# A change to a kernel

A Trainium2 kernel in Tile. Each change is traced through the code before it is run; then its result is given, and at the end why.

## The reference

~~~python
import jax
import jax.numpy as jnp
from jax import lax
import numpy as np
D_MODEL = 2048
BATCH = 1
SEQ = 512
DEPTH = 1
D_MIX = D_MODEL
D_RWKV = D_MIX // 2
RWKV_HEAD = 64
RWKV_HEADS = D_RWKV // RWKV_HEAD
D_POOL = D_MIX - D_RWKV
POOL_WINDOWS = (2, 4, 8, 16)
N_POOL_GROUPS = len(POOL_WINDOWS)
POOL_GROUP = D_POOL // N_POOL_GROUPS
DECAY_LORA = max(32, int(round(1.8 * D_RWKV ** 0.5 / 32)) * 32)
AAA_LORA = max(32, int(round(1.8 * D_RWKV ** 0.5 / 32)) * 32)
GATE_LORA = max(32, int(round(0.6 * D_RWKV ** 0.8 / 32)) * 32)
RWKV_SPLITS = (D_RWKV, 2 * D_RWKV, 3 * D_RWKV, 3 * D_RWKV + DECAY_LORA, 3 * D_RWKV + DECAY_LORA + AAA_LORA)
N_RWKV_COLS = 3 * D_RWKV + DECAY_LORA + AAA_LORA + GATE_LORA
D_IN = N_RWKV_COLS + D_POOL
D_FF = ((8 * D_MODEL // 3 + 255) // 256) * 256
CONV_WIDTH = 3
N_MOD = 6
RMS_EPS = 1e-6
GN_EPS = 64e-5
L2_EPS = 1e-12
kernel_name = 'hymba_rwkv7_pool_convffn_adaln'
def _rmsnorm(x, g):
    xf = x.astype(jnp.float32)
    y = xf * lax.rsqrt(jnp.mean(xf * xf, axis=-1, keepdims=True) + RMS_EPS)
    return (y * g.astype(jnp.float32)).astype(x.dtype)
def _token_shift(z):
    return jnp.pad(z, ((0, 0), (1, 0), (0, 0)))[:, :-1]
def _wkv7_scan(r, w, k, v, a, b):
    B, T, H, N = r.shape
    def step(S, inp):
        r_t, w_t, k_t, v_t, a_t, b_t = inp
        sa = jnp.einsum('bhvk,bhk->bhv', S, a_t)
        S = S * w_t[:, :, None, :] + sa[..., None] * b_t[:, :, None, :] + v_t[..., None] * k_t[:, :, None, :]
        y = jnp.einsum('bhvk,bhk->bhv', S, r_t)
        return S, y
    xs = (jnp.moveaxis(r, 1, 0), jnp.moveaxis(w, 1, 0), jnp.moveaxis(k, 1, 0),
          jnp.moveaxis(v, 1, 0), jnp.moveaxis(a, 1, 0), jnp.moveaxis(b, 1, 0))
    S0 = jnp.zeros((B, H, N, N), jnp.float32)
    _, ys = lax.scan(step, S0, xs)
    return jnp.moveaxis(ys, 0, 1)
def _rwkv7_mixer(p, mu, w0, w2, a0, a2, g2, k_k, k_a, r_k, ln_w, ln_b):
    B, T, _ = p.shape
    f32 = jnp.float32
    p = p + mu * (_token_shift(p) - p)
    r, k, v, xw, xa, xg = jnp.split(p, list(RWKV_SPLITS), axis=-1)
    w = -jax.nn.softplus(-(w0 + jnp.tanh(xw) @ w2)) - 0.5
    a = jax.nn.sigmoid(a0 + xa @ a2)
    g = jax.nn.sigmoid(xg) @ g2
    def heads(z):
        return z.reshape(B, T, RWKV_HEADS, RWKV_HEAD)
    kk = heads(k * k_k).astype(f32)
    kk = kk / jnp.maximum(jnp.sqrt(jnp.sum(kk * kk, axis=-1, keepdims=True)), L2_EPS)
    k = k * (1.0 + (a - 1.0) * k_a)
    r_h, k_h, v_h, a_h = heads(r), heads(k), heads(v), heads(a)
    decay = jnp.exp(-jnp.exp(heads(w).astype(f32)))
    y = _wkv7_scan(r_h.astype(f32), decay, k_h.astype(f32), v_h.astype(f32),
                   -kk, kk * a_h.astype(f32))
    mean = jnp.mean(y, axis=-1, keepdims=True)
    var = jnp.mean(jnp.square(y - mean), axis=-1, keepdims=True)
    y = ((y - mean) * lax.rsqrt(var + GN_EPS)).reshape(B, T, D_RWKV)
    y = (y * ln_w.astype(f32) + ln_b.astype(f32)).astype(p.dtype)
    bonus = jnp.sum(r_h * k_h * r_k, axis=-1, keepdims=True) * v_h
    return (y + bonus.reshape(B, T, D_RWKV)) * g
def _pool_mixer(u, pool_w, pool_b, pool_scale):
    B, T, _ = u.shape
    uf = u.astype(jnp.float32).reshape(B, T, N_POOL_GROUPS, POOL_GROUP)
    cs = jnp.cumsum(uf, axis=1)
    pos = jnp.arange(1, T + 1, dtype=jnp.float32)
    outs = []
    for gi, win in enumerate(POOL_WINDOWS):
        c_g = cs[:, :, gi]
        lag = jnp.pad(c_g, ((0, 0), (win, 0), (0, 0)))[:, :T]
        mean = (c_g - lag) / jnp.minimum(pos, win)[None, :, None]
        outs.append(mean - uf[:, :, gi])
    z = jnp.stack(outs, axis=2).astype(u.dtype)
    z = jnp.einsum('btgc,gcd->btgd', z, pool_w) + pool_b
    return z.reshape(B, T, D_POOL) * pool_scale
def _conv_ffn(h, w_up, conv_w, conv_b, w_down):
    T = h.shape[1]
    u = h @ w_up
    up = jnp.pad(u, ((0, 0), (CONV_WIDTH - 1, 0), (0, 0)))
    y = conv_b
    for j in range(CONV_WIDTH):
        y = y + conv_w[j] * up[:, j:j + T]
    val, gate = jnp.split(y, 2, axis=-1)
    return (jax.nn.silu(gate) * val) @ w_down
def setup_inputs(seed: int = 0) -> dict:
    key = jax.random.key(seed)
    ks = jax.random.split(key, 27)
    L = DEPTH
    def nrm(k, shape, scale):
        return jax.random.normal(k, shape, jnp.float32) * scale
    ratio = jnp.arange(D_RWKV, dtype=jnp.float32) / (D_RWKV - 1)
    w0 = (-7.0 + 5.0 * ratio ** 0.85 + 0.5)[None, :] + nrm(ks[5], (L, D_RWKV), 0.1)
    return {
        'x': nrm(ks[0], (BATCH, SEQ, D_MODEL), 1.0),
        'c': nrm(ks[1], (BATCH, D_MODEL), 1.0),
        'w_ada': nrm(ks[2], (L, D_MODEL, N_MOD * D_MODEL), D_MODEL ** -0.5),
        'b_ada': nrm(ks[3], (L, N_MOD * D_MODEL), 0.01),
        'norm1_g': 1.0 + nrm(ks[4], (L, D_MODEL), 0.05),
        'w_in': nrm(ks[6], (L, D_MODEL, D_IN), D_MODEL ** -0.5),
        'mu_shift': jax.random.uniform(ks[7], (L, N_RWKV_COLS), jnp.float32),
        'w0': w0,
        'w2': nrm(ks[8], (L, DECAY_LORA, D_RWKV), 0.5 * DECAY_LORA ** -0.5),
        'a0': nrm(ks[9], (L, D_RWKV), 0.1),
        'a2': nrm(ks[10], (L, AAA_LORA, D_RWKV), AAA_LORA ** -0.5),
        'g2': nrm(ks[11], (L, GATE_LORA, D_RWKV), GATE_LORA ** -0.5),
        'k_k': 0.85 + nrm(ks[12], (L, D_RWKV), 0.05),
        'k_a': 1.0 + nrm(ks[13], (L, D_RWKV), 0.05),
        'r_k': nrm(ks[14], (L, RWKV_HEADS, RWKV_HEAD), 0.1),
        'ln_x_w': 1.0 + nrm(ks[15], (L, D_RWKV), 0.05),
        'ln_x_b': nrm(ks[16], (L, D_RWKV), 0.01),
        'pool_w': nrm(ks[17], (L, N_POOL_GROUPS, POOL_GROUP, POOL_GROUP), POOL_GROUP ** -0.5),
        'pool_b': nrm(ks[18], (L, N_POOL_GROUPS, POOL_GROUP), 0.01),
        'pool_scale': 1.0 + nrm(ks[19], (L, D_POOL), 0.05),
        'w_out': nrm(ks[20], (L, D_MIX, D_MODEL), D_MIX ** -0.5),
        'norm2_g': 1.0 + nrm(ks[21], (L, D_MODEL), 0.05),
        'w_up': nrm(ks[22], (L, D_MODEL, 2 * D_FF), D_MODEL ** -0.5),
        'conv_w': nrm(ks[23], (L, CONV_WIDTH, 2 * D_FF), CONV_WIDTH ** -0.5),
        'conv_b': nrm(ks[24], (L, 2 * D_FF), 0.01),
        'w_down': nrm(ks[25], (L, D_FF, D_MODEL), D_FF ** -0.5),
        'norm_f_g': 1.0 + nrm(ks[26], (D_MODEL,), 0.05),
    }
def reference(x, c, w_ada, b_ada, norm1_g, w_in, mu_shift, w0, w2, a0, a2, g2,
              k_k, k_a, r_k, ln_x_w, ln_x_b, pool_w, pool_b, pool_scale, w_out,
              norm2_g, w_up, conv_w, conv_b, w_down, norm_f_g):
    c_act = jax.nn.silu(c)
    for l in range(DEPTH):
        mod = c_act @ w_ada[l] + b_ada[l]
        sh1, sc1, gt1, sh2, sc2, gt2 = jnp.split(mod[:, None, :], N_MOD, axis=-1)
        h = _rmsnorm(x, norm1_g[l]) * (1.0 + sc1) + sh1
        p = h @ w_in[l]
        y_rwkv = _rwkv7_mixer(p[..., :N_RWKV_COLS], mu_shift[l], w0[l], w2[l], a0[l], a2[l],
                              g2[l], k_k[l], k_a[l], r_k[l], ln_x_w[l], ln_x_b[l])
        y_pool = _pool_mixer(p[..., N_RWKV_COLS:], pool_w[l], pool_b[l], pool_scale[l])
        mix = jnp.concatenate([y_rwkv, y_pool], axis=-1) @ w_out[l]
        x = x + gt1 * mix
        h = _rmsnorm(x, norm2_g[l]) * (1.0 + sc2) + sh2
        x = x + gt2 * _conv_ffn(h, w_up[l], conv_w[l], conv_b[l], w_down[l])
    return _rmsnorm(x, norm_f_g)
_drawn_inputs = setup_inputs
def setup_inputs(seed=0):
    import zlib
    import numpy as np
    out = dict(_drawn_inputs(seed))
    spreads = {}
    factors = {'b_ada': 3.512,
     'w2': 2.745,
     'a0': 5.366,
     'ln_x_w': 4.883,
     'ln_x_b': 46.041,
     'pool_b': 8.0,
     'pool_scale': 2.686,
     'conv_b': 8.0}
    for name, (base, spread) in spreads.items():
        noise = np.random.default_rng([zlib.crc32(name.encode()), seed]).standard_normal(out[name].shape)
        drawn = base * np.exp(spread * noise) if base else spread * noise
        out[name] = jnp.asarray(drawn.astype(out[name].dtype))
    for name, factor in factors.items():
        out[name] = (out[name] * factor).astype(out[name].dtype)
    return out
~~~

## The kernel

This version passes the check below. Parts that the changes do not touch are left out, as marked.

~~~python
from contextlib import ExitStack
import numpy as np
import concourse.bass as bass
import concourse.tile as tile
from concourse import mybir
from concourse._compat import with_exitstack
F32 = mybir.dt.float32
F32R = mybir.dt.float32r
BF16 = mybir.dt.bfloat16
AF = mybir.ActivationFunctionType
ALU = mybir.AluOpType
PSUM = bass.MemoryType.PSUM
P = 128
T = 512
D = 2048
KT = D // P
# ... lines 17 to 22 stand in the diff
COLS = {}
_n = 0
for _name, _w in (
    ("b_ada", 96), ("n1", 16), ("n2", 16), ("nf", 16), ("mu", 27), ("w0", 8), ("a0", 8),
    ("kk", 8), ("ka", 8), ("rk", 8), ("lnw", 8), ("lnb", 8), ("pb", 8), ("psc", 8),
# ... lines 28 to 37 left out
def block_kernel(ctx, tc, a, out, stop=None, dbg=None):
    nc = tc.nc
    V, S, G, PE = nc.vector, nc.scalar, nc.gpsimd, nc.tensor
    cp = ctx.enter_context(tc.tile_pool(name="const", bufs=1))
    actp = ctx.enter_context(tc.tile_pool(name="act", bufs=1))
    wp = ctx.enter_context(tc.tile_pool(name="wts", bufs=2))
    vec = cp.tile([P, NCOL], F32, tag="vec", name="vec")
    nc.sync.dma_start(vec, a["vec"][:, :])
# ... lines 46 to 62 stand in the diff
        return vec[:, COLS[name] + lo : COLS[name] + hi]
    eps = cp.tile([P, 3], F32, tag="eps", name="eps")
    nc.gpsimd.memset(eps[:, 0:1], 1e-6)
    nc.gpsimd.memset(eps[:, 1:2], 64e-5)
    nc.gpsimd.memset(eps[:, 2:3], 0.0)
    drv = cp.tile([P, 27 + 8 + 8], F32, tag="drv", name="drv")
    V.tensor_scalar(drv[:, 0:27], cols("mu", 0, 27), -1.0, 1.0, op0=ALU.mult, op1=ALU.add)
    V.tensor_scalar(drv[:, 27:35], cols("ka", 0, 8), -1.0, 1.0, op0=ALU.mult, op1=ALU.add)
    V.tensor_mul(drv[:, 35:43], cols("pb", 0, 8), cols("psc", 0, 8))
    mod = cp.tile([P, 96], F32, tag="mod", name="mod")
    gsc1 = cp.tile([P, KT], F32, tag="gsc1", name="gsc1")
# ... lines 74 to 91 stand in the diff
        lo = actp.tile([P, T], F32R, tag=f"al{k}", name=f"al{k}")
        V.tensor_tensor(lo, src, hi[:, :].bitcast(F32), op=ALU.subtract)
        return hi, lo
    def rms_scale(pool, pss):
        std = pool.tile([P, T], F32, tag="std", name="std", bufs=1)
        S.activation(std, pss, AF.Sqrt, bias=eps[:, 0:1], scale=1.0 / D)
        rstd = pool.tile([P, T], F32, tag="rstd", name="rstd", bufs=1)
        V.reciprocal(rstd, std)
        return rstd
    mixd = [tc.dram_tile([P, T], F32, name=f"mixd{i}") for i in range(16)]
    first = {}
    p0ctx = ExitStack()
# ... lines 104 to 110 stand in the diff
            xt = p0.tile([P, 2, T], F32, tag=f"x{i}", name=f"x{i}")
            nc.sync.dma_start(xt, a["xT"][:, 2 * i : 2 * i + 2, :])
            xs += [xt[:, 0, :], xt[:, 1, :]]
        with tc.tile_pool(name="ps00", bufs=1, space=PSUM) as ps00:
            pst = ps00.tile([P, T], F32, tag="st", name="pst")
            for k in range(KT):
                sq = p0.tile([P, T], F32, tag="sq", name="sq", bufs=2)
# ... lines 118 to 121 left out
        ps0 = ps0ctx.enter_context(tc.tile_pool(name="ps0", bufs=1, space=PSUM))
        pf = [ps0.tile([P, T], F32, tag=f"pf{i}", name=f"pf{i}") for i in range(8)]
        H = []
        for k in range(KT):
            for part in (1, 0):
                j = part * 16 + k
                wa = p0.tile([P, D], F32, tag="wa", name="wa", bufs=4)
                nc.sync.dma_start(wa, a["ada1"][j, :, :])
                jk = p0.tile([P, D], BF16, tag="jk", name="jk", bufs=1)
                V.scalar_tensor_tensor(jk, wa, 1.0, cb, op0=ALU.mult, op1=ALU.mult,
                                       accum_out=mod[:, j : j + 1])
            V.scalar_tensor_tensor(gsc1[:, k : k + 1], mod[:, 16 + k : 17 + k], b1p[:, k : k + 1],
                                   col("n1", k), op0=ALU.add, op1=ALU.mult)
            V.tensor_add(mod[:, k : k + 1], mod[:, k : k + 1], col("b_ada", k))
            V.tensor_mul(xs[k], xs[k], rstd)
# ... lines 137 to 146 stand in the diff
        if True:
            def shift(ps, m, dst):
                S.activation(dst, ps, AF.Copy, scale=drv[:, m : m + 1])
# ... lines 150 to 156 stand in the diff
            xg1 = ra.tile([P, T], F32, tag="xg1", name="xg1")
            shift(pf[1], 25, xg1)
            S.activation(xg1, xg1, AF.Sigmoid)
# ... lines 160 to 171 stand in the diff
            ps0ctx.close()
    def pool_group(gi):
        win = WINS[gi]
        zs = []
        for i in range(2):
            cur = upad[i]
            lo = 1
# ... lines 179 to 185 stand in the diff
                lo += step
                nb += 1
            z = ring("z")
            V.scalar_tensor_tensor(z, cur[:, 16:], 1.0 / win, upad[i][:, 16:], op0=ALU.mult, op1=ALU.subtract)
            V.tensor_mul(z[:, 0:win], cur[:, 16 : 16 + win], prec[:, 0:win])
# ... lines 191 to 247 stand in the diff
        cs = ra.tile([P, NC, 129], F32, tag="sg", name="cs", bufs=2)
        V.tensor_tensor_scan(cs[:, :, :].rearrange("p c t -> p (c t)"), scanm[:, :, :].rearrange("p c t -> p (c t)"),
                             sg[:, :, :].rearrange("p c t -> p (c t)"), 0.0, op0=ALU.mult, op1=ALU.add)
        mid = ra.tile([P, NC, 1], F32, tag="mid", name="mid", bufs=2)
        V.tensor_copy(mid, cs[:, :, 64:65])
        V.tensor_sub(cs, cs, mid[:, :, :].to_broadcast([P, NC, 129]))
        ep = ra.tile([P, NC, 129], F32, tag="ep", name="ep")
# ... lines 255 to 318 stand in the diff
        for s in range(14, -1, -1):
            n = 15 - s
            pv = prod[:, 0 : n * n].rearrange("p (j t) -> p j t", j=n)
            V.tensor_tensor(
                pv,
                nl[:, s : s + 1, s + 1 : 16].to_broadcast([64, n, n]),
                xyl[:, 1, s + 1 : 16, s + 1 : 16].rearrange("p t j -> p j t"),
                op=ALU.mult,
# ... lines 327 to 404 stand in the diff
                    if c:
                        V.scalar_tensor_tensor(o, pc[HS[h], 256:320], f[HS[h]], sf[HS[h], HS[h]], op0=ALU.mult, op1=ALU.add)
# ... lines 407 to 480 stand in the diff
        if acc is None:
            acc = rb.tile([P, T], F32, tag="acc", name="acc")
            S.activation(acc, src, AF.Square)
        else:
# ... lines 485 to 487 left out
        return acc
    acc = None
    for fg in range(4):
        pss = [psb() for _ in range(4)]
# ... lines 492 to 510 stand in the diff
    H = []
    for k in range(KT):
        t = rb.tile([P, T], F32, tag="t0", name="h2", bufs=2)
        V.tensor_mul(t, x2[k], rstd)
        S.activation(t, t, AF.Identity, bias=mod[:, 48 + k : 49 + k], scale=gsc2[:, k : k + 1])
        H.append(split_act(k, t))
    if stop == "B":
# ... lines 518 to 529 stand in the diff
        S.activation(y, ps, AF.Identity, bias=col("cb", j), scale=col("cw", 176 + j))
        V.scalar_tensor_tensor(y[:, 1:T], ps[:, 0 : T - 1], col("cw", 88 + j), y[:, 1:T], op0=ALU.mult, op1=ALU.add)
        V.scalar_tensor_tensor(y[:, 2:T], ps[:, 0 : T - 2], col("cw", j), y[:, 2:T], op0=ALU.mult, op1=ALU.add)
        return y
    j0 = 0
    acc = None
    for gi, gn in enumerate(GROUPS):
        A = []
        for jj in range(gn):
# ... lines 539 to 541 left out
            S.activation(yg, yg, AF.Silu)
            V.tensor_mul(yv, yv, yg)
            hi = rb.tile([P, T], F32R, tag=f"fh{jj}", name="fh")
            S.copy(hi, yv)
# ... lines 546 to 558 stand in the diff
        j0 += gn
    pst = psb()
    PE.matmul(pst, ones, acc, start=True, stop=True)
    rstd = rms_scale(rb, pst)
# ... lines 563 to 565 left out
def pack(x, c, w_ada, b_ada, norm1_g, w_in, mu_shift, w0, w2, a0, a2, g2, k_k, k_a, r_k, ln_x_w, ln_x_b,
         pool_w, pool_b, pool_scale, w_out, norm2_g, w_up, conv_w, conv_b, w_down, norm_f_g):
    f = np.float32
    A = lambda t: np.asarray(t, f)
    C = np.ascontiguousarray
# ... lines 571 to 582 left out
    put("lnw", ln_x_w[0]); put("lnb", ln_x_b[0]); put("pb", A(pool_b[0]).reshape(-1)); put("psc", pool_scale[0])
    put("cw", A(conv_w[0]).reshape(-1)); put("cb", conv_b[0])
    o["vec"] = vec
    o["c"] = A(c)
# ... lines 587 to 593 stand in the diff
        for i, n in enumerate("rkv"):
            starts[f"{n}{p}"] = i * 1024 + p * P
        starts[f"u{p}"] = 3360 + p * P
    blk = np.zeros((35, KT, P, P), f)
# ... lines 598 to 605 left out
    o["wout"] = ftiles(A(w_out[0]))
    wu = A(w_up[0]).reshape(D, 2, NF, P).transpose(0, 2, 1, 3).reshape(D, 88 * P)
    o["wup"] = ftiles(wu)
    o["wdn"] = ftiles(A(w_down[0]))
    lora = np.zeros((NP, P, 3, P), f)
# ... lines 611 to 617 left out
    eye = np.eye(P, dtype=f)
    bo = (i[:, None] // 64 == i[None] // 64).astype(f)
    o["cmat"] = C(np.stack([eye, bo, bo / f(64), eye - bo / f(64), np.ones((P, P), f)], 1))
    lt = (i[:, None] < i[None]).astype(f)
    le = (i[:, None] <= i[None]).astype(f)
    o["mask4"] = C(np.stack([lt, le, lt, le], 1))
    ml = np.zeros((P, 2, 64), f)
    tt, ss = (i % 64)[:, None], np.arange(64)[None]
    for n, kb in enumerate((4, 5)):
        ml[:, n] = ((tt >> kb) % 2 == 1) & ((ss >> kb) == (tt >> kb) - 1)
    o["mlev"] = ml
    o["lanei"] = C(np.broadcast_to(np.eye(16, dtype=f), (64, 16, 16)))
    o["prec"] = C(np.broadcast_to(1.0 / np.arange(1, 17, dtype=f), (P, 16)))
    return o
def kernel(**inputs):
    import concourse.bacc as bacc
# ... lines 634 to 646 left out
~~~

## The check

Each version is built for the chip and then run in the instruction-level simulator with its race detector on. The run must end, and the outputs must be finite and agree with the reference within bounds. A version can fail by a data race, a semaphore race, a deadlock, NaN or inf, wrong values, a read of memory that it has not written, or a refusal by the build. The simulator fills memory that was never written with NaN and refuses most reads of bytes that still belong to an earlier tile. Tile gives a tile its slot at its first write; tiles of one tag take their slots in the order in which the code first writes them, while other ready work may be reordered; a deadlock over slots is found when the kernel is built. The race detector takes semaphore waits and drains, with what follows from them, as order. Queue order serves between TensorE's matmuls and transposes, except in the row-tile case below; on another engine it does not order a compute instruction's write after an earlier compute instruction's read, whatever the distance. It also counts as data races, when nothing orders them, two engines on one PSUM bank and 32-partition quadrant, reads included; two matmuls from different row tiles of one tiling mode into one bank and quadrant; and two Pool instructions in which different Q7 cores both read or both write the same 16 partitions, the cores being counted from each operand's start partition. A wait on an engine's compute instruction covers its earlier compute instructions. Most reads of SBUF or PSUM bytes last written under another tensor's name are refused, padding included.

## Change 1, to the kernel above

~~~diff
--- before.py
+++ after.py
@@ -17,6 +17,7 @@
 NF = 44
 NP = 8
 NC = 4
+WC = 512
 Q = float(np.exp(-0.5))
 WINS = (2, 4, 8, 16)
 GROUPS = (8, 8, 8, 8, 8, 4)
@@ -46,17 +47,17 @@
     cmat = cp.tile([P, 5, P], F32, tag="cmat", name="cmat")
     nc.sync.dma_start(cmat, a["cmat"][:, :, :])
     ident, bones, bmean, cent, ones = (cmat[:, i, :] for i in range(5))
-    mask4 = cp.tile([P, 4, P], F32, tag="mask4", name="mask4")
-    nc.gpsimd.dma_start(mask4, a["mask4"][:, :, :])
+    masks = cp.tile([P, 4, P], F32, tag="masks", name="masks")
+    nc.sync.dma_start(masks, a["mask4"][:, :, :])
     mlev = cp.tile([P, 2, 64], F32, tag="mlev", name="mlev")
-    nc.gpsimd.dma_start(mlev, a["mlev"][:, :, :])
+    nc.sync.dma_start(mlev, a["mlev"][:, :, :])
     scanm = cp.tile([P, NC, 129], F32, tag="scanm", name="scanm")
     nc.gpsimd.memset(scanm, 1.0)
     nc.gpsimd.memset(scanm[:, :, 0:1], 0.0)
     lanei = cp.tile([64, 16, 16], F32, tag="lanei", name="lanei")
-    nc.gpsimd.dma_start(lanei, a["lanei"][:, :, :])
+    nc.sync.dma_start(lanei, a["lanei"][:, :, :])
     prec = cp.tile([P, 16], F32, tag="prec", name="prec")
-    nc.gpsimd.dma_start(prec, a["prec"][:, :])
+    nc.sync.dma_start(prec, a["prec"][:, :])
     def col(name, i):
         return vec[:, COLS[name] + i : COLS[name] + i + 1]
     def cols(name, lo, hi):
@@ -74,18 +75,26 @@
     gsc2 = cp.tile([P, KT], F32, tag="gsc2", name="gsc2")
     b1p = cp.tile([P, KT], F32, tag="b1p", name="b1p")
     V.tensor_scalar_add(b1p, cols("b_ada", 16, 32), 1.0)
-    def split_weights(src, n):
-        raw = wp.tile([P, 1024], F32, tag="wraw", name="wraw", bufs=3)
-        nc.sync.dma_start(raw[:, :n], src)
-        hi = wp.tile([P, 1024], F32R, tag="whi", name="whi")
-        S.copy(hi[:, :n], raw[:, :n])
-        lo = wp.tile([P, 1024], F32R, tag="wlo", name="wlo")
-        V.tensor_tensor(lo[:, :n], raw[:, :n], hi[:, :n].bitcast(F32), op=ALU.subtract)
+    def split_weights(src):
+        raw = wp.tile([P, WC], F32, tag="wraw", name="wraw", bufs=4)
+        nc.sync.dma_start(raw, src)
+        hi = wp.tile([P, WC], F32R, tag="whi", name="whi", bufs=3)
+        S.copy(hi, raw)
+        lo = wp.tile([P, WC], F32R, tag="wlo", name="wlo", bufs=3)
+        V.tensor_tensor(lo, raw, hi[:, :].bitcast(F32), op=ALU.subtract)
         return hi, lo
     def mm3(ps, wh, wl, xh, xl, start, stop):
         PE.matmul(ps, wh, xh, start=start, stop=False)
         PE.matmul(ps, wh, xl, start=False, stop=False)
         PE.matmul(ps, wl, xh, start=False, stop=stop)
+    def project(ps, src, acts, start=True, stop=True):
+        n = len(acts)
+        for k0 in range(0, n, WC // P):
+            wh, wl = split_weights(src[:, k0 * P : k0 * P + WC])
+            for kk in range(WC // P):
+                k = k0 + kk
+                sl = slice(kk * P, (kk + 1) * P)
+                mm3(ps, wh[:, sl], wl[:, sl], *acts[k], start=start and k == 0, stop=stop and k == n - 1)
     def split_act(k, src):
         hi = actp.tile([P, T], F32R, tag=f"ah{k}", name=f"ah{k}")
         S.copy(hi, src)
@@ -104,7 +113,7 @@
     p0 = p0ctx.enter_context(tc.tile_pool(name="p0", bufs=1))
     if True:
         cb = p0.tile([P, D], F32, tag="cb", name="cb")
-        nc.gpsimd.dma_start(cb, a["c"][0:1, :].partition_broadcast(P))
+        nc.sync.dma_start(cb, a["c"][0:1, :].partition_broadcast(P))
         S.activation(cb, cb, AF.Silu)
         xs = []
         for i in range(8):
@@ -137,10 +146,11 @@
             h = p0.tile([P, T], F32, tag="h", name="h", bufs=2)
             S.activation(h, xs[k], AF.Identity, bias=mod[:, k : k + 1], scale=gsc1[:, k : k + 1])
             H.append(split_act(k, h))
-            wh, wl = split_weights(a["win0"][k, :, :], 1024)
-            for i in range(8):
-                sl = slice(i * P, (i + 1) * P)
-                mm3(pf[i], wh[:, sl], wl[:, sl], *H[k], start=k == 0, stop=k == KT - 1)
+            for i0 in range(0, 8, WC // P):
+                wh, wl = split_weights(a["win0"][k, :, i0 * P : i0 * P + WC])
+                for ii in range(WC // P):
+                    sl = slice(ii * P, (ii + 1) * P)
+                    mm3(pf[i0 + ii], wh[:, sl], wl[:, sl], *H[k], start=k == 0, stop=k == KT - 1)
         p0ctx.close()
         actx = ExitStack()
         ra = actx.enter_context(tc.tile_pool(name="ra", bufs=1))
@@ -150,7 +160,9 @@
                 V.scalar_tensor_tensor(dst[:, 1:T], ps[:, 0 : T - 1], col("mu", m), dst[:, 1:T],
                                        op0=ALU.mult, op1=ALU.add)
             def ring(name):
-                return ra.tile([P, T], F32, tag="ring", name=name, bufs=9)
+                return ring16(name)[:, 16:]
+            def ring16(name):
+                return ra.tile([P, 16 + T], F32, tag="ring", name=name, bufs=7)
             xwa = ra.tile([P, T], F32, tag="xwa", name="xwa")
             shift(pf[0], 24, xwa)
             S.activation(xwa[0:64, :], xwa[0:64, :], AF.Tanh)
@@ -160,12 +172,14 @@
             xg2 = ra.tile([P, T], F32, tag="xg2", name="xg2")
             shift(pf[2], 26, xg2)
             S.activation(xg2, xg2, AF.Sigmoid)
-            rkv = []
+            def vtile(name):
+                return ra.tile([P, T], F32, tag="v", name=name, bufs=2)
+            rkv0 = []
             for i, m in ((3, 0), (4, 8), (5, 16)):
-                t = ring("rkv")
+                t = vtile("v") if i == 5 else ring("rkv")
                 shift(pf[i], m, t)
-                rkv.append(t)
-            upad = [ra.tile([P, 16 + T], F32, tag=f"upad{i}", name=f"upad{i}") for i in range(2)]
+                rkv0.append(t)
+            upad = [ring16("upad") for i in range(2)]
             for i in range(2):
                 nc.gpsimd.memset(upad[i][:, 0:16], 0.0)
                 S.copy(upad[i][:, 16:], pf[6 + i])
@@ -179,7 +193,7 @@
             step = 1
             nb = 0
             while step < win:
-                nxt = ra.tile([P, 16 + T], F32, tag=f"sw{nb % 2}", name="sw")
+                nxt = ring16("sw")
                 V.tensor_add(nxt[:, lo:], cur[:, lo:], cur[:, lo - step : 16 + T - step])
                 cur = nxt
                 step *= 2
@@ -191,57 +205,71 @@
             V.tensor_sub(z[:, 0:win], z[:, 0:win], upad[i][:, 16 : 16 + win])
             zs.append(z)
         pw = ra.tile([P, 2, 256], F32, tag="pw", name="pw")
-        nc.gpsimd.dma_start(pw, a["poolw"][gi, :, :, :])
+        nc.sync.dma_start(pw, a["poolw"][gi, :, :, :])
         for d in range(2):
-            ps = rwtile()
+            ps = atile()
             for i in range(2):
                 PE.matmul(ps, pw[:, i, d * P : (d + 1) * P], zs[i], start=i == 0, stop=i == 1)
             j = gi * 2 + d
             mx = ring("mxp")
             S.activation(mx, ps, AF.Identity, bias=drv[:, 35 + j : 36 + j], scale=col("psc", j))
-            nc.gpsimd.dma_start(mixd[8 + j], mx)
+            nc.sync.dma_start(mixd[8 + j], mx)
     psctx = ExitStack()
     psa = psctx.enter_context(tc.tile_pool(name="psa", bufs=1, space=PSUM))
     def mmtile():
         return psa.tile([P, T], F32, tag="mm", name="mm", bufs=2)
-    def rwtile():
-        return psa.tile([P, T], F32, tag="rw", name="rw", bufs=2)
+    def atile():
+        return psa.tile([P, T], F32, tag="pa", name="pa", bufs=2)
+    def btile():
+        return psa.tile([P, T], F32, tag="pb", name="pb", bufs=2)
+    def ctile(tag):
+        return psa.tile([P, T], F32, tag=tag, name=tag)
     def win_tile(fi):
         ps = mmtile()
-        for half in range(2):
-            wh, wl = split_weights(a["win1"][fi - 8, :, half * 1024 : (half + 1) * 1024], 1024)
-            for kk in range(8):
-                k = half * 8 + kk
-                sl = slice(kk * P, (kk + 1) * P)
-                mm3(ps, wh[:, sl], wl[:, sl], *H[k], start=k == 0, stop=k == KT - 1)
+        project(ps, a["win1"][fi - 8, :, :], H)
         return ps
     sbd = [ra.tile([P, P], F32, tag=f"sbd{i}", name=f"sbd{i}") for i in range(2)]
     for t in sbd:
-        nc.gpsimd.memset(t, 0.0)
+        G.memset(t, 0.0)
+    xy = ra.tile([P, 2, 8, 64], F32, tag="xy", name="xy")
+    G.memset(xy, 0.0)
+    dxz = [tc.dram_tile([32, 2, 32, 32], F32, name=f"dxz{i}") for i in range(2)]
+    for i in range(2):
+        nc.sync.dma_start(dxz[i][:, :, :, :].rearrange("l w i j -> (l w i j)").rearrange("(p n) -> p n", p=P),
+                          xy[:, :, :, 0:32])
     cq = [None]
-    modq = ra.tile([P, 4, 64], F32, tag="modq", name="modq")
-    def ada_rest(n0, n1):
+    modq = ra.tile([P, 4, 16], F32, tag="modq", name="modq")
+    def ada_gate1(n0, n1):
         for n in range(n0, n1):
-            kq, j = divmod(n, 64)
+            kq, j = divmod(n, 16)
             if j == 0:
                 cq[0] = ra.tile([P, T], F32, tag="cq", name="cq")
-                nc.gpsimd.dma_start(cq[0], a["c"][0:1, kq * T : (kq + 1) * T].partition_broadcast(P))
+                nc.sync.dma_start(cq[0], a["c"][0:1, kq * T : (kq + 1) * T].partition_broadcast(P))
                 S.activation(cq[0], cq[0], AF.Silu)
-            wa = ra.tile([P, T], F32, tag="war", name="war", bufs=3)
-            nc.gpsimd.dma_start(wa, a["ada2"][kq, j, :, :])
+            wa = ra.tile([P, T], F32, tag="war", name="war", bufs=2)
+            nc.sync.dma_start(wa, a["ada2"][kq, j, :, :])
             jk = ra.tile([P, T], BF16, tag="jkr", name="jkr")
             V.scalar_tensor_tensor(jk, wa, 1.0, cq[0], op0=ALU.mult, op1=ALU.mult,
                                    accum_out=modq[:, kq, j : j + 1])
-    def pair(p, rkv):
+    HS = (slice(0, 64), slice(64, 128))
+    BS = tuple(slice(32 * b, 32 * b + 32) for b in range(4))
+    def ch(t):
+        return t[:, :].rearrange("p (c t) -> p c t", c=NC)
+    def r8(t, n=64):
+        return t[:, 0 : 8 * n].rearrange("p (s j) -> p s j", s=8)
+    class Pair:
+        pass
+    def stage_a(p, rkv):
+        q = Pair()
         r, k, v = rkv
-        lw = ra.tile([P, 3, P], F32, tag="lw", name="lw", bufs=2)
-        nc.gpsimd.dma_start(lw, a["lora"][p, :, :, :])
-        psw = rwtile()
+        lw = q.lw = ra.tile([P, 3, P], F32, tag="lw", name="lw", bufs=2)
+        nc.sync.dma_start(lw, a["lora"][p, :, :, :])
+        psw = atile()
         PE.matmul(psw, lw[0:64, 0, :], xwa[0:64, :], start=True, stop=True)
         sg = ra.tile([P, NC, 129], F32, tag="sg", name="sg", bufs=2)
-        nc.gpsimd.memset(sg[:, :, 0:1], 0.0)
-        S.activation(sg[:, :, 1:129], psw[:, :].rearrange("p (c t) -> p c t", c=NC), AF.Sigmoid, bias=col("w0", p))
-        psal = rwtile()
+        G.memset(sg[:, :, 0:1], 0.0)
+        S.activation(sg[:, :, 1:129], ch(psw), AF.Sigmoid, bias=col("w0", p))
+        psal = atile()
         PE.matmul(psal, lw[64:128, 0, :], xwa[64:128, :], start=True, stop=True)
         al = ring("al")
         S.activation(al, psal, AF.Sigmoid, bias=col("a0", p))
@@ -255,64 +283,37 @@
         S.activation(ep, cs, AF.Exp, scale=-Q)
         em = ra.tile([P, NC, 129], F32, tag="em", name="em")
         S.activation(em, cs, AF.Exp, scale=Q)
-        fdec = ra.tile([P, NC - 1, 1], F32, tag="fdec", name="fdec", bufs=2)
+        fdec = q.fdec = ra.tile([P, NC - 1, 1], F32, tag="fdec", name="fdec", bufs=2)
         V.tensor_mul(fdec, ep[:, 0 : NC - 1, 128:129], em[:, 1:NC, 0:1])
-        def ch(t):
-            return t[:, :].rearrange("p (c t) -> p c t", c=NC)
         sq = ring("sq")
         S.activation(sq, k, AF.Square, scale=col("kk", p))
-        psn = rwtile()
+        psn = atile()
         PE.matmul(psn, bones, sq, start=True, stop=True)
         inv = ring("inv")
         V.tensor_scalar_max(inv, psn, 1e-24)
         S.activation(inv, inv, AF.Ln)
         S.activation(inv, inv, AF.Exp, scale=-0.5)
-        kk = ring("kkn")
-        V.scalar_tensor_tensor(kk, k, col("kk", p), inv, op0=ALU.mult, op1=ALU.mult)
-        k2 = ring("k2")
-        S.activation(k2, al, AF.Identity, bias=drv[:, 27 + p : 28 + p], scale=col("ka", p))
-        V.tensor_mul(k2, k2, k)
-        ar = ra.tile([P, NC, 2, P], F32, tag="ar", name="ar")
-        V.scalar_tensor_tensor(ar[:, :, 0, :], ch(kk), -1.0, ep[:, :, 0:128], op0=ALU.mult, op1=ALU.mult)
-        V.tensor_mul(ar[:, :, 1, :], ch(r), ep[:, :, 1:129])
-        bt = ring("bt")
-        V.tensor_mul(bt, kk, al)
+        V.scalar_tensor_tensor(inv, k, col("kk", p), inv, op0=ALU.mult, op1=ALU.mult)
+        ar = q.ar = ra.tile([P, NC, 2, P], F32, tag="ar", name="ar", bufs=2)
+        V.scalar_tensor_tensor(ar[:, :, 0, :], ch(inv), -1.0, ep[:, :, 0:128], op0=ALU.mult, op1=ALU.mult)
+        bt = q.bt = ra.tile([P, T], F32, tag="bt", name="bt", bufs=2)
+        V.tensor_mul(bt, inv, al)
         V.tensor_mul(ch(bt), ch(bt), em[:, :, 1:129])
-        kt = ring("kt")
-        V.tensor_mul(ch(kt), ch(k2), em[:, :, 1:129])
-        rk = ring("rk")
-        V.scalar_tensor_tensor(rk, r, col("rk", p), k2, op0=ALU.mult, op1=ALU.mult)
-        psb = rwtile()
-        PE.matmul(psb, bones, rk, start=True, stop=True)
-        bv = ra.tile([P, T], F32, tag="bv", name="bv")
-        V.tensor_mul(bv, psb, v)
-        tok = []
-        for nm, src in (("vT", v), ("bT", bt), ("kT", kt)):
-            pst = rwtile()
+        nt = q.nt = ra.tile([P, 8, P], F32, tag="nt", name="nt", bufs=2)
+        ntv = nt[:, :, :].rearrange("p (c h) t -> p h c t", h=2)
+        for h in range(2):
+            ps = atile()
             for c in range(NC):
-                PE.transpose(pst[:, c * P : (c + 1) * P], src[:, c * P : (c + 1) * P], ident)
-            t = ra.tile([P, NC, P], F32, tag=nm, name=nm)
-            S.copy(t, pst[:, :].rearrange("p (c t) -> p c t", c=NC))
-            tok.append(t)
-        vT, bT, kT = tok
-        nt = ra.tile([P, 8, P], F32, tag="nt", name="nt")
-        L = []
-        for c in range(NC):
-            lc = ra.tile([P, 2, 3, P], F32, tag=f"L{c}", name=f"L{c}")
-            for h in range(2):
-                hs = slice(64 * h, 64 * h + 64)
-                ps = psa.tile([P, 4, P], F32, tag="sys", name="sys", bufs=2)
-                PE.matmul(ps[:, 0:2, :], bt[hs, c * P : (c + 1) * P], ar[hs, c, :, :], start=True, stop=True)
-                PE.matmul(ps[:, 2:4, :], kt[hs, c * P : (c + 1) * P], ar[hs, c, :, :], start=True, stop=True)
-                V.tensor_mul(nt[:, 2 * c + h, :], ps[:, 0, :], mask4[:, 0, :])
-                V.tensor_mul(lc[:, h, :, :], ps[:, 1:4, :], mask4[:, 1:4, :])
-            L.append(lc)
-        dn = tc.dram_tile([8, 16, 8, 16], F32, name=f"dn{p}")
-        for b in range(8):
-            nc.gpsimd.dma_start(dn[b, :, :, :], nt[16 * b : 16 * b + 16, :, 16 * b : 16 * b + 16])
+                PE.matmul(ps[:, c * P : (c + 1) * P], bt[HS[h], c * P : (c + 1) * P], ar[HS[h], c, 0, :],
+                          start=True, stop=True)
+            V.tensor_mul(ntv[:, h, :, :], ch(ps), masks[:, 0:1, :].to_broadcast([P, NC, P]))
+        dn = tc.dram_tile([32, 32, 32], F32, name=f"dn{p}")
+        for b in range(4):
+            nc.sync.dma_start(dn[8 * b : 8 * b + 8, :, :].rearrange("s i j -> i s j"), nt[BS[b], :, BS[b]])
         nl = ra.tile([64, 16, 16], F32, tag="nl", name="nl")
-        for b in range(8):
-            nc.gpsimd.dma_start(nl[8 * b : 8 * b + 8, :, :], dn[b, :, :, :].rearrange("i s j -> s i j"))
+        for e in range(2):
+            es = slice(16 * e, 16 * e + 16)
+            nc.sync.dma_start(nl[32 * e : 32 * e + 32, :, :], dn[0:32, es, es])
         xyl = ra.tile([64, 2, 16, 16], F32, tag="xyl", name="xyl")
         V.tensor_copy(xyl[:, 1, :, :], lanei)
         prod = ra.tile([64, 256], F32, tag="prod", name="prod")
@@ -327,78 +328,120 @@
             )
             V.tensor_reduce(xyl[:, 1, s, s + 1 : 16], pv, axis=mybir.AxisListType.X, op=ALU.add)
         V.tensor_copy(xyl[:, 0, :, :], xyl[:, 1, :, :].rearrange("p i j -> p j i"))
-        dx = tc.dram_tile([64, 2, 16, 16], F32, name=f"dx{p}")
-        nc.gpsimd.dma_start(dx, xyl)
-        xy = ra.tile([P, 2, 8, 64], F32, tag="xy", name="xy")
-        nc.gpsimd.memset(xy, 0.0)
-        for b in range(8):
+        dx = dxz[p % 2]
+        for e in range(2):
+            es = slice(16 * e, 16 * e + 16)
             for w in range(2):
-                o = 16 * (b % 4)
-                nc.gpsimd.dma_start(xy[16 * b : 16 * b + 16, w, :, o : o + 16],
-                                    dx[8 * b : 8 * b + 8, w, :, :].rearrange("s i j -> i s j"))
+                nc.sync.dma_start(dx[:, w, es, es], xyl[32 * e : 32 * e + 32, w, :, :])
+        x4 = q.x4 = ra.tile([P, 8, 2, 32], F32, tag="x4", name="x4")
+        for b in range(4):
+            nc.sync.dma_start(x4[BS[b], :, :, :], dx[8 * b : 8 * b + 8, :, :, :].rearrange("s w i j -> i s w j"))
+        V.tensor_mul(ar[:, :, 1, :], ch(r), ep[:, :, 1:129])
+        k2 = ring("k2")
+        S.activation(k2, al, AF.Identity, bias=drv[:, 27 + p : 28 + p], scale=col("ka", p))
+        V.tensor_mul(k2, k2, k)
+        kt = q.kt = ra.tile([P, T], F32, tag="kt", name="kt", bufs=2)
+        V.tensor_mul(ch(kt), ch(k2), em[:, :, 1:129])
+        V.scalar_tensor_tensor(k2, r, col("rk", p), k2, op0=ALU.mult, op1=ALU.mult)
+        psb = atile()
+        PE.matmul(psb, bones, k2, start=True, stop=True)
+        bv = q.bv = ra.tile([P, T], F32, tag="bv", name="bv", bufs=2)
+        V.tensor_mul(bv, psb, v)
+        q.v = v
+        return q
+    def stage_b(p, q):
+        nt, x4 = q.nt, q.x4
+        X, Y = x4[:, :, 0, :], x4[:, :, 1, :]
+        pT = btile()
+        for s in range(8):
+            for b in range(4):
+                PE.matmul(pT[BS[b], s * 32 : s * 32 + 32], nt[BS[b], s, BS[b]], X[BS[b], s, :], start=True, stop=True,
+                          tile_position=(32 * b, 32 * b))
+        Tm = ra.tile([P, 8, 32], F32, tag="Tm", name="Tm4")
+        V.tensor_mul(Tm, r8(pT, 32), mlev[:, 0:1, 0:32].to_broadcast([P, 8, 32]))
+        pX = btile()
+        for w in range(2):
+            for s in range(8):
+                o = 256 * w + s * 32
+                for b in range(4):
+                    l, r_ = (Y, Tm) if w == 0 else (Tm, Y)
+                    PE.matmul(pX[BS[b], o : o + 32], l[BS[b], s, :], r_[BS[b], s, :], start=True, stop=True,
+                              tile_position=(32 * b, 32 * b))
+        for b in range(4):
+            o = 32 * (b % 2)
+            V.tensor_add(xy[BS[b], :, :, o : o + 32], x4[BS[b]].rearrange("p s w j -> p w s j"),
+                         pX[BS[b], :].rearrange("p (w s j) -> p w s j", w=2, s=8))
         X, Y = xy[:, 0, :, :], xy[:, 1, :, :]
-        y2 = ra.tile([P, 8, 64], F32, tag="y2", name="y2")
-        HS = (slice(0, 64), slice(64, 128))
-        def r8(t):
-            return t[:, :].rearrange("p (s j) -> p s j", s=8)
-        for lev in range(2):
-            pT = rwtile()
-            for s in range(8):
-                for h in range(2):
-                    PE.matmul(pT[HS[h], s * 64 : s * 64 + 64], nt[HS[h], s, HS[h]], X[HS[h], s, :], start=True, stop=True)
-            Tm = ra.tile([P, 8, 64], F32, tag="Tm", name="Tm")
-            V.tensor_mul(Tm, r8(pT), mlev[:, lev : lev + 1, :].to_broadcast([P, 8, 64]))
-            pX = rwtile()
-            for s in range(8):
-                for h in range(2):
-                    PE.matmul(pX[HS[h], s * 64 : s * 64 + 64], Y[HS[h], s, :], Tm[HS[h], s, :], start=True, stop=True)
-            pY = rwtile()
-            for s in range(8):
-                for h in range(2):
-                    PE.matmul(pY[HS[h], s * 64 : s * 64 + 64], Tm[HS[h], s, :], Y[HS[h], s, :], start=True, stop=True)
-            V.tensor_add(X, X, r8(pX))
-            if lev == 0:
-                V.tensor_add(Y, Y, r8(pY))
-            else:
-                V.tensor_add(Y[0:64], Y[0:64], r8(pY)[0:64])
-                V.tensor_add(y2[64:128], Y[64:128], r8(pY)[64:128])
-        pT = rwtile()
+        pT = btile()
         for s in range(8):
-            PE.matmul(pT[64:128, s * 64 : s * 64 + 64], nt[0:64, s, 64:128], X[0:64, s, :], start=True, stop=True)
+            for h in range(2):
+                PE.matmul(pT[HS[h], s * 64 : s * 64 + 64], nt[HS[h], s, HS[h]], X[HS[h], s, :], start=True, stop=True)
+        Tm = ra.tile([P, 8, 64], F32, tag="Tm", name="Tm")
+        V.tensor_mul(Tm, r8(pT), mlev[:, 1:2, :].to_broadcast([P, 8, 64]))
+        pX = btile()
+        for s in range(8):
+            PE.matmul(pX[0:64, s * 64 : s * 64 + 64], Y[0:64, s, :], Tm[0:64, s, :], start=True, stop=True)
+        pY = btile()
+        for s in range(8):
+            for h in range(2):
+                PE.matmul(pY[HS[h], s * 64 : s * 64 + 64], Tm[HS[h], s, :], Y[HS[h], s, :], start=True, stop=True)
+        x5 = ra.tile([64, 8, 64], F32, tag="x5", name="x5")
+        V.tensor_add(x5, X[0:64], r8(pX)[0:64])
+        y1 = q.y1 = ra.tile([64, 8, 64], F32, tag="y1", name="y1")
+        y2 = q.y2 = ra.tile([P, 8, 64], F32, tag="y2", name="y2")
+        V.tensor_add(y2[64:128], Y[64:128], r8(pY)[64:128])
+        V.tensor_add(y1, Y[0:64], r8(pY)[0:64])
+        pT = btile()
+        for s in range(8):
+            PE.matmul(pT[64:128, s * 64 : s * 64 + 64], nt[0:64, s, 64:128], x5[:, s, :], start=True, stop=True)
         Tm = ra.tile([P, 8, 64], F32, tag="Tm", name="Tm6")
         S.copy(Tm[64:128], r8(pT)[64:128])
-        pY = rwtile()
+        pY = btile()
         for s in range(8):
             PE.matmul(pY[0:64, s * 64 : s * 64 + 64], Tm[64:128, s, :], y2[64:128, s, :], start=True, stop=True)
         S.copy(y2[0:64], r8(pY)[0:64])
-        py = psa.tile([P, T], F32, tag="y", name="py")
+    def stage_c(p, q):
+        ar, bt, kt, v, y1, y2 = q.ar, q.bt, q.kt, q.v, q.y1, q.y2
+        py = ctile("y")
         st = None
         for c in range(NC):
-            pc = psa.tile([P, T], F32, tag="ch", name="pc")
+            cl = slice(c * P, (c + 1) * P)
+            pst = btile()
+            for i, src in enumerate((v, bt, kt)):
+                PE.transpose(pst[:, i * P : (i + 1) * P], src[:, cl], ident)
+            tok = ra.tile([P, 3, P], F32, tag="tok", name="tok", bufs=2)
+            S.copy(tok, pst[:, 0 : 3 * P].rearrange("p (i t) -> p i t", i=3))
+            lc = ra.tile([P, 2, 3, P], F32, tag="L", name="L", bufs=2)
+            for h in range(2):
+                ps = btile()
+                PE.matmul(ps[:, 0:128], bt[HS[h], cl], ar[HS[h], c, 1, :], start=True, stop=True)
+                PE.matmul(ps[:, 128:384], kt[HS[h], cl], ar[HS[h], c, :, :], start=True, stop=True)
+                V.tensor_mul(lc[:, h, :, :], ps[:, 0:384].rearrange("p (i t) -> p i t", i=3), masks[:, 1:4, :])
+            pc = ctile("ch")
             for m in range(2):
                 ms = slice(64 * m, 64 * m + 64)
                 if c:
                     PE.matmul(pc[ms, 0:128], ar[:, c, 0, ms], st, start=True, stop=False)
                 for h in range(2):
-                    o = pc[ms, 64 * h : 64 * h + 64]
-                    PE.matmul(o, L[c][:, h, 1, ms], vT[:, c, HS[h]], start=c == 0, stop=c == 0 or h == 1)
+                    PE.matmul(pc[ms, 64 * h : 64 * h + 64], lc[:, h, 1, ms], tok[:, 0, HS[h]], start=c == 0,
+                              stop=c == 0 or h == 1)
             R = ra.tile([P, P], F32, tag="R", name="R", bufs=2)
             S.copy(R, pc[:, 0:128])
             for h in range(2):
                 s = 2 * c + h
-                PE.matmul(pc[0:64, 128 + 64 * h : 192 + 64 * h], Y[0:64, s, :], R[0:64, HS[h]], start=True, stop=True)
+                PE.matmul(pc[0:64, 128 + 64 * h : 192 + 64 * h], y1[:, s, :], R[0:64, HS[h]], start=True, stop=True)
                 PE.matmul(pc[64:128, 128 + 64 * h : 192 + 64 * h], y2[:, s, :], R[:, HS[h]], start=True, stop=True)
             U = ra.tile([P, P], F32, tag="U", name="U", bufs=2)
             V.tensor_copy(U, pc[:, 128:256])
             if c < NC - 1:
                 for h in range(2):
                     o = pc[HS[h], 256:320]
-                    PE.matmul(o, kT[:, c, HS[h]], vT[:, c, HS[h]], start=True, stop=False)
-                    PE.matmul(o, bT[:, c, HS[h]], U[:, HS[h]], start=False, stop=True)
+                    PE.matmul(o, tok[:, 2, HS[h]], tok[:, 0, HS[h]], start=True, stop=False)
+                    PE.matmul(o, tok[:, 1, HS[h]], U[:, HS[h]], start=False, stop=True)
                 sn = sbd[c % 2]
-                f = fdec[:, c, :]
+                f = q.fdec[:, c, :]
                 if c:
-                    sf = ra.tile([P, P], F32, tag="sf", name="sf", bufs=2)
+                    sf = ra.tile([P, P], F32, tag="sf", name="sf")
                     S.activation(sf, st, AF.Copy, scale=f)
                 for h in range(2):
                     o = sn[HS[h], HS[h]]
@@ -407,74 +450,104 @@
                     else:
                         V.tensor_scalar_mul(o, pc[HS[h], 256:320], f[HS[h]])
             for h in range(2):
-                o = py[HS[h], c * P : (c + 1) * P]
+                o = py[HS[h], cl]
                 if c:
                     PE.matmul(o, st[HS[h], HS[h]], ar[HS[h], c, 1, :], start=True, stop=False)
-                PE.matmul(o, vT[:, c, HS[h]], L[c][:, h, 2, :], start=c == 0, stop=False)
-                PE.matmul(o, U[:, HS[h]], L[c][:, h, 0, :], start=False, stop=True)
+                PE.matmul(o, tok[:, 0, HS[h]], lc[:, h, 2, :], start=c == 0, stop=False)
+                PE.matmul(o, U[:, HS[h]], lc[:, h, 0, :], start=False, stop=True)
             if c < NC - 1:
                 st = sn
-        y = ring("y")
+        y = ra.tile([P, T], F32, tag="post", name="y", bufs=2)
         S.copy(y, py)
-        pyc = rwtile()
+        pyc = ctile("y")
         PE.matmul(pyc, cent, y, start=True, stop=True)
-        sq = ring("sqy")
+        sq = ra.tile([P, T], F32, tag="post", name="sqy", bufs=2)
         S.activation(sq, pyc, AF.Square)
-        pv = rwtile()
+        pv = ctile("ch")
         PE.matmul(pv, bmean, sq, start=True, stop=True)
-        rs = ring("rs")
+        rs = ra.tile([P, T], F32, tag="post", name="rs", bufs=2)
         S.activation(rs, pv, AF.Ln, bias=eps[:, 1:2])
         S.activation(rs, rs, AF.Exp, scale=-0.5)
         V.tensor_mul(rs, pyc, rs)
         S.activation(rs, rs, AF.Identity, bias=col("lnb", p), scale=col("lnw", p))
-        V.tensor_add(rs, rs, bv)
-        pg = rwtile()
-        PE.matmul(pg, lw[:, 1, :], xg1, start=True, stop=False)
-        PE.matmul(pg, lw[0:32, 2, :], xg2[0:32, :], start=False, stop=True)
+        V.tensor_add(rs, rs, q.bv)
+        pg = ctile("ch")
+        PE.matmul(pg, q.lw[:, 1, :], xg1, start=True, stop=False)
+        PE.matmul(pg, q.lw[0:32, 2, :], xg2[0:32, :], start=False, stop=True)
         V.tensor_mul(rs, rs, pg)
-        nc.gpsimd.dma_start(mixd[p], rs)
-    fi = 8
-    for p in range(NP):
+        nc.sync.dma_start(mixd[p], rs)
+    sp = {}
+    def win_pair(p):
+        for i in range(3):
+            ps = win_tile(8 + 3 * (p - 1) + i)
+            t = ra.tile([P, T], F32, tag="spill", name="spill", bufs=2)
+            shift(ps, 8 * i + p, t)
+            d = tc.dram_tile([P, T], F32, name=f"sp{p}_{i}")
+            nc.sync.dma_start(d, t)
+            sp[p, i] = d
+    def start_pair(p):
         if p:
             rkv = []
             for i in range(3):
-                ps = win_tile(fi)
-                fi += 1
-                t = ring("rkv")
-                shift(ps, 8 * i + p, t)
+                t = vtile("v") if i == 2 else ring("rkv")
+                nc.sync.dma_start(t, sp[p, i])
                 rkv.append(t)
-        pair(p, rkv)
-        ada_rest(32 * p, 32 * p + 32)
-        if p == 0:
-            pool_group(0)
+        else:
+            rkv = rkv0
+        return stage_a(p, rkv)
+    def hp():
+        return tc.high_priority(offset=100000)
+    pool_group(0)
+    with hp():
+        q = start_pair(0)
+        stage_b(0, q)
+    win_pair(1)
+    for p in range(NP):
+        if p + 1 < NP:
+            if p + 2 < NP:
+                win_pair(p + 2)
+            with hp():
+                qn = start_pair(p + 1)
+        with hp():
+            stage_c(p, q)
+            if p + 1 < NP:
+                stage_b(p + 1, qn)
+                q = qn
+        ada_gate1(8 * p, 8 * p + 8)
     for gi in range(1, 4):
         upad = []
         for i in range(2):
-            ps = win_tile(fi)
-            fi += 1
-            u = ra.tile([P, 16 + T], F32, tag=f"upad{i}", name=f"upad{i}")
-            nc.gpsimd.memset(u[:, 0:16], 0.0)
+            ps = win_tile(29 + 2 * (gi - 1) + i)
+            u = ring16("upad")
+            G.memset(u[:, 0:16], 0.0)
             S.copy(u[:, 16:], ps)
             upad.append(u)
         pool_group(gi)
     V.tensor_add(modq[:, 0, :], modq[:, 0, :], modq[:, 1, :])
     V.tensor_add(modq[:, 2, :], modq[:, 2, :], modq[:, 3, :])
     V.tensor_add(modq[:, 0, :], modq[:, 0, :], modq[:, 2, :])
-    V.tensor_add(mod[:, 32:96], modq[:, 0, :], cols("b_ada", 32, 96))
-    V.scalar_tensor_tensor(gsc2, mod[:, 64:80], 1.0, cols("n2", 0, 16), op0=ALU.add, op1=ALU.mult)
+    V.tensor_add(mod[:, 32:48], modq[:, 0, :], cols("b_ada", 32, 48))
     psctx.close()
     actx.close()
     if stop == "A":
         return
     rb = ctx.enter_context(tc.tile_pool(name="rb", bufs=1))
     psm = ctx.enter_context(tc.tile_pool(name="psm", bufs=8, space=PSUM))
+    cb2 = rb.tile([P, D], F32, tag="cb2", name="cb2")
+    nc.sync.dma_start(cb2, a["c"][0:1, :].partition_broadcast(P))
+    S.activation(cb2, cb2, AF.Silu)
+    def ada(j):
+        wa = rb.tile([P, D], F32, tag="wa2", name="wa2", bufs=2)
+        nc.sync.dma_start(wa, a["ada3"][j - 48, :, :])
+        jk = rb.tile([P, D], BF16, tag="jk2", name="jk2")
+        V.scalar_tensor_tensor(jk, wa, 1.0, cb2, op0=ALU.mult, op1=ALU.mult, accum_out=mod[:, j : j + 1])
     def psb():
         return psm.tile([P, T], F32, tag="b", name="b")
     korder = list(range(8, 16)) + list(range(8))
     M = {}
     for k in korder:
         t = rb.tile([P, T], F32, tag="t0", name="mxl", bufs=2)
-        nc.gpsimd.dma_start(t, mixd[k])
+        nc.sync.dma_start(t, mixd[k])
         M[k] = split_act(k, t)
     x2 = []
     def sumsq(acc, src):
@@ -492,19 +565,20 @@
         for half in (1, 0):
             for i in range(4):
                 f = fg * 4 + i
-                wh, wl = split_weights(a["wout"][f, :, half * 1024 : (half + 1) * 1024], 1024)
-                for kk in range(8):
-                    k = half * 8 + kk
-                    sl = slice(kk * P, (kk + 1) * P)
-                    mm3(pss[i], wh[:, sl], wl[:, sl], *M[k], start=k == 8, stop=k == 7)
+                project(pss[i], a["wout"][f, :, half * 1024 : (half + 1) * 1024],
+                        [M[half * 8 + kk] for kk in range(8)], start=half == 1, stop=half == 0)
+            for j in range(4):
+                ada(48 + fg * 8 + (1 - half) * 4 + j)
         for i in range(4):
             f = fg * 4 + i
             xt = rb.tile([P, T], F32, tag="t1", name="xr", bufs=2)
-            nc.gpsimd.dma_start(xt, a["xT"][:, f, :])
+            nc.sync.dma_start(xt, a["xT"][:, f, :])
             t = rb.tile([P, T], F32, tag=f"x2_{f}", name=f"x2_{f}")
             V.scalar_tensor_tensor(t, pss[i], mod[:, 32 + f : 33 + f], xt, op0=ALU.mult, op1=ALU.add)
             x2.append(t)
             acc = sumsq(acc, t)
+    V.tensor_add(mod[:, 48:80], mod[:, 48:80], cols("b_ada", 48, 80))
+    V.scalar_tensor_tensor(gsc2, mod[:, 64:80], 1.0, cols("n2", 0, 16), op0=ALU.add, op1=ALU.mult)
     pst = psb()
     PE.matmul(pst, ones, acc, start=True, stop=True)
     rstd = rms_scale(rb, pst)
@@ -518,12 +592,7 @@
         return
     def up_tile(n):
         ps = psb()
-        for half in range(2):
-            wh, wl = split_weights(a["wup"][n, :, half * 1024 : (half + 1) * 1024], 1024)
-            for kk in range(8):
-                k = half * 8 + kk
-                sl = slice(kk * P, (kk + 1) * P)
-                mm3(ps, wh[:, sl], wl[:, sl], *H[k], start=k == 0, stop=k == KT - 1)
+        project(ps, a["wup"][n, :, :], H)
         return ps
     def conv(ps, j, tag):
         y = rb.tile([P, T], F32, tag=tag, name=tag, bufs=2)
@@ -546,13 +615,15 @@
             lo = rb.tile([P, T], F32R, tag=f"fl{jj}", name="fl")
             V.tensor_tensor(lo, yv, hi[:, :].bitcast(F32), op=ALU.subtract)
             A.append((hi, lo))
+            if gi == 0:
+                ada(80 + 2 * jj)
+                ada(81 + 2 * jj)
+                if jj == gn - 1:
+                    V.tensor_add(mod[:, 80:96], mod[:, 80:96], cols("b_ada", 80, 96))
         last = gi == len(GROUPS) - 1
         for f in range(16):
             ps = psb()
-            wh, wl = split_weights(a["wdn"][f, :, j0 * P : (j0 + gn) * P], gn * P)
-            for jj in range(gn):
-                sl = slice(jj * P, (jj + 1) * P)
-                mm3(ps, wh[:, sl], wl[:, sl], *A[jj], start=jj == 0, stop=jj == gn - 1)
+            project(ps, a["wdn"][f, :, j0 * P : (j0 + gn) * P], A)
             V.scalar_tensor_tensor(x2[f], ps, mod[:, 80 + f : 81 + f], x2[f], op0=ALU.mult, op1=ALU.add)
             if last:
                 acc = sumsq(acc, x2[f])
@@ -587,7 +658,8 @@
     o["xT"] = C(A(x)[0].T.reshape(KT, P, T).transpose(1, 0, 2))
     wa = A(w_ada[0]).T.reshape(96, P, D)
     o["ada1"] = C(wa[:32])
-    o["ada2"] = C(wa[32:].reshape(64, P, 4, T).transpose(2, 0, 1, 3))
+    o["ada2"] = C(wa[32:48].reshape(16, P, 4, T).transpose(2, 0, 1, 3))
+    o["ada3"] = C(wa[48:])
     wi = A(w_in[0])
     starts = {"T0": 3072, "T1": 3200, "T2": 3328}
     for p in range(NP):
~~~

### Trace

1. Diff in order.
   - Adds `WC = 512`. Renames `mask4` to `masks`. Moves constant loads from Pool to SP.
   - `split_weights` works on 512 columns, with `wraw` 4 bufs and `whi`/`wlo` 3. `project` is new.
   - `win0` is split in two halves over `pf[0..7]`.
   - `ring` becomes `[P, 528]` with 7 bufs, shared with `upad` and `sw`. Tag `v` has 2 bufs.
   - PSUM tags are `mm` 2, `pa` 2, `pb` 2, `y` 1, `ch` 1.
   - `xy` is zeroed once. `dxz` is two DRAM tiles. `ada_gate1` covers 16 columns.
   - `pair` is split into `stage_a`/`stage_b`/`stage_c`. The 16-blocks go through 32-blocks (`dn [32,32,32]`, `x4`), and the first merge level uses 32x32 PE tiles.
   - `win_pair` spills r, k, v to DRAM. The main loop is software pipelined with `hp()`.
   - Phase B gains `cb2`, `wa2`, `jk2` and `ada(j)`. `pack` splits `ada2` into `ada2` and `ada3`.

2. `project`. With n = 16, `k0` = 0, 4, 8, 12. `start` holds only at k = 0 and `stop` only at k = 15. For `wout`, half 1 starts and half 0 stops, eight acts each. For `wdn`, groups of 8 and 4 are multiples of 4, so no slice overruns. In `win0`, `i0` = 0, 4 covers `pf[0..7]`. Correct.

3. PSUM. 2+2+2+1+1 = 8 banks, and `ps0ctx.close()` precedes `psa`. On `ch`, `pc`, `pv` and `pg` follow one another, each read before the next write. On `y`, `S.copy(y, py)` precedes `pyc`. No bank is oversubscribed.

4. Does `ring` with 7 slots deadlock? Code order is r0, k0, upad0, upad1, sw, z, sw: seven live or used. The eighth, z1, can take the first `sw`, whose last reader is z0's fix-up. Slots come from a free pool, so r0 need not leave first. `mxp` can then take the slot of upad0 or of the second `sw`. For window 16 the live set is two upads, z0, `cur` and `nxt`. In `stage_a` six tiles (r, k, al, sq, inv, k2) are used, all dead by its end. The cycle does not form.

5. The pipeline order is `stage_a(p+1)`, `stage_c(p)`, `stage_b(p+1)`.
   - `lw`, `fdec`, `ar`, `bt`, `kt`, `nt`, `bv` and `v` have 2 bufs: tile p is last read in `stage_c(p)`, before tile p+2 is written.
   - `x4` (1 buf) is read in `stage_b(p)` before `stage_a(p+1)`. `y1`/`y2` are read in `stage_c(p)` before `stage_b(p+1)` writes.
   - `post`: y is last read by the `cent` matmul, before `rs` takes its slot.

6. Spill indices: `8 + 3*(p-1) + i` runs 8..28, and pool groups start at `29`. `win_pair(1)` precedes the loop and `win_pair(p+2)` runs to 7. Every `sp[p, i]` exists before `start_pair(p)`.

7. Space during phase A, in bytes. Act 65536, weights 20480, constants about 11.4K with 595 columns of `vec`. The `ra` tags sum to about 114016 (ring 14784, ar 8192, nt 8192, L 6144 and the rest). The total is about 211.4K bytes, below the limit of about 208 KiB by little more than 1K. Phase B adds 28672 for `cb2`, `wa2` and `jk2`. Its total depends on the tags passed to `conv` and on `sumsq`'s tile, in lines left out. If conv used its own two tags the total would pass the limit; if it shares `t0`/`t1` it fits. This cannot be settled from the print.

8. PE tiles. `tile_position=(32 * b, 32 * b)` with operands and output on `BS[b]`. Do two row tiles meet in one bank and quadrant? Quadrant b is written only by row tile b, so the four diagonal tiles stay apart. The Trainium skill's PSUM page places collisions per bank and quadrant. No collision.

9. DRAM block layout. `dn[8b+s]` holds the 32-block of system s. `nl[32e + 8b + s]` is its diagonal 16-block e. `dx[:, w, es, es]` writes the two diagonal 16-blocks, and the off-diagonal ones keep the zeros loaded from `xy`. `x4[BS[b], s, w, j]` then holds local columns 0..31, for both even and odd b. All bytes are written before being read.

10. First merge. `pT[BS[b], s*32 : s*32+32]` also holds local columns 0..31 of quadrant b. The mask is `mlev[:, 0:1, 0:32].to_broadcast([P, 8, 32])`. Does it select the lower 16-block in each quadrant?
    - The unchanged `pack` line gives `((tt >> kb) % 2 == 1) & ((ss >> kb) == (tt >> kb) - 1)`, with `tt = i % 64`, `ss` = 0..63 and `kb = 4`.
    - b = 0, partition 20: tt>>4 = 1, which needs ss>>4 = 0, so columns 0..15 are one. Correct. b = 2 is the same.
    - b = 1, partition 52: tt>>4 = 3, which needs ss>>4 = 2, columns 32..47. The slice 0:32 contains none of them. Partitions 32..47 have tt>>4 = 2, which is even, so zero.
    - b = 3 has tt = 32..63 and behaves as b = 1.
    The mask is zero over quadrants 1 and 3.

11. Consequence. `Tm` is zero on `BS[1]` and `BS[3]`, so both w halves of `pX` are zero there. `V.tensor_add(xy[BS[b], ...], x4[BS[b]], pX)` then copies `x4` with its zero off-diagonal 16x16 block. The removed code kept blocks at `16 * (b % 4)` in a 64-wide layout, where `mlev[:, lev]` matched; the new layout is local to 32.

12. Does anything restore the block? Level 5 uses `mlev[:, 1:2, :]` with the 64-wide `xy`. It multiplies the faulty Y blocks and fills only rows 32..63 by columns 0..31. The final step joins halves of 64. Nothing revisits the missing block. `y1`, `y2` and then `U` in `stage_c` are wrong in every head and chunk, for the last 16 tokens of every 64 directly, and later states through `sbd`. Dropped entries are products of normalised keys scaled by `al`, with sixteen summed per row, so the error is not rounding. It reaches `mixd[p]` through the group norm and `lnw`, drawn near 4.9.

13. Remaining places. `masks[:, 1:4, :]` is le, lt, le, matching bt·ar1, kt·ar0, kt·ar1. `ntv` maps slot 2c+h. `x5` and `y1` cover partitions 0..63 and `y2` both halves before use. `ada` covers 48..79, then 80..95, with the bias added before use. `modq` gets 64 writes. `xy` keeps its zero off-blocks because level 5 no longer writes in place.

14. Weighing. The mask fault is certain on every schedule and leaves finite numbers. The only rival met earlier is a space refusal in phase B, which rests on unseen tags. No race or slot cycle was found. The forecast is finite outputs that disagree with the reference.

Verdict before the run: it gives wrong values (chance of passing: 4 in 100).

### Result

The version gave wrong values.

~~~text
output 0 (1, 512, 2048): relative error 2.226e-01 (under 2e-2 is asked for); farthest at (0, 317, 514): 7.143436908721924 for 3.359856367111206
~~~

## Trying a fix

Steps 10 to 12 found this fault. Output 0's relative error of 2.226e-01 against 2e-2 fits the zero mask in quadrants 1 and 3. `mlev[:, 0:1, 0:32]` needs block-local columns, so `pack` must supply them; the `kb = 5` mask is already local.

~~~diff
--- before.py
+++ after.py
@@ -697,5 +697,5 @@
     tt, ss = (i % 64)[:, None], np.arange(64)[None]
     for n, kb in enumerate((4, 5)):
-        ml[:, n] = ((tt >> kb) % 2 == 1) & ((ss >> kb) == (tt >> kb) - 1)
+        ml[:, n] = ((tt >> kb) % 2 == 1) & ((ss >> kb) == 0)
     o["mlev"] = ml
     o["lanei"] = C(np.broadcast_to(np.eye(16, dtype=f), (64, 16, 16)))
~~~

For `kb = 4`, rows 16..31 of every quadrant now select columns 0..15, which is the missing block. For `kb = 5`, rows 32..63 still select columns 0..31, as before. Shapes, tiles, space and order of instructions are unchanged, so only values can change. The remaining risk is a second value fault hidden by the first; the block transfers, the `w` operands and the `ada` ranges recount correctly. A pass is likely. Chance of passing: 93 in 100.

The patched version passed the check.

The run confirms that the packed mask was the fault and that nothing else stood behind it in this check; the patched version was not run on a chip. The patch cures the arithmetic, adds no order and gives up nothing of the change. The cause's "so `pack` must supply them" is too strong: the kernel could instead slice `mlev` per block, on `BS[b]` from column `32 * (b % 2)`, at the price of four multiplies for one.

## Why change 1 failed

The columns of a mask that are multiplied into a block have to be the ones that stand for that block's own columns. The rule comes from the code, from the `kb = 4` line of `pack` against the slice `0:32`. Before the change, blocks stood at `16 * (b % 4)` in 64 columns, and the whole width `mlev[:, lev : lev + 1, :]` was used, so the numbering by `i % 64` matched them. A chip would compute the same wrong numbers.

The trace in hindsight. The forecast before the first run was right, and steps 10 to 12 decided it. Step 5 is inexact on `nt`: tile p is last read in `stage_b(p)`, not in `stage_c(p)`. That is earlier, so its slot argument stands. Step 12 is inexact on level 5: rows 32..63 by columns 0..31 is what `pX` fills in X, while `pY` fills the transposed block of Y, rows 0..31 by columns 32..63. Neither is the missing block, so its conclusion stands. The farthest point also fits step 12: token 317 is 61 modulo 64, inside the last 16 of its 64. Step 7 left phase B's space open because lines were left out; the version ran to a numeric comparison, so the build found room. The same run shows no slot deadlock, as step 4 argued, and no reported race, as steps 3 and 8 argued.

To carry over. When a blocked algorithm's tile moves from a wide layout to one local to a smaller block, evaluate every unchanged constant mask that it slices in each of the smaller blocks, the odd ones included, on a partition whose row should select something; a row that is rightly zero shows nothing.
